# A change to a kernel

A Trainium2 kernel in Tile. Each change is traced through the code before it is run; then its result is given, and at the end why.

## The inputs

From the reference program:

~~~python
D_MODEL = 1024
BATCH = 1
SEQ = 256
DEPTH = 2
DH = 64
QBLK = 128
NSA_HEADS = 8
NSA_GROUPS = 2
NSA_R = NSA_HEADS // NSA_GROUPS
L_CMP = 32
D_CMP = 16
CMP_HIDDEN = 128
L_SLC = 64
N_SEL = 8
WINDOW = 512
MLA_HEADS = 4
MLA_NOPE = 64
MLA_ROPE = 32
MLA_V = 64
MLA_Q_LORA = 384
MLA_KV_LORA = 128
ROPE_THETA = 10000.0
FOX_HEADS = 4
XA_HEADS = 4
MEM_LEN = 256
D_FF = 4 * D_MODEL
T5_BUCKETS = 32
T5_MAX_DIST = 128
NSA_W = NSA_HEADS * DH
NSA_KV = NSA_GROUPS * DH
MLA_W = MLA_HEADS * MLA_V
FOX_W = FOX_HEADS * DH
XA_W = XA_HEADS * DH
IN_SIZES = (NSA_W, NSA_KV, NSA_KV, NSA_KV, NSA_KV, NSA_KV, NSA_KV, 3 * NSA_HEADS,
            MLA_Q_LORA, MLA_KV_LORA, MLA_ROPE,
            FOX_W, FOX_W, FOX_W, FOX_HEADS)
N_IN = sum(IN_SIZES)
DN_ALPHA = (2 * DEPTH) ** 0.25
DN_BETA = (8 * DEPTH) ** -0.25
LN_EPS = 1e-5
RMS_EPS = 1e-6
NEG = -1e30
FORCE = 1e4
kernel_name = 'hybrid_nsa_mla_fox_block'
_drawn_inputs = setup_inputs
def setup_inputs(seed: int = 0) -> dict:
    key = jax.random.key(seed)
    ks = jax.random.split(key, 32)
    L = DEPTH
    def dense(k, shape, fan_in, scale=1.0):
        return jax.random.normal(k, shape, jnp.float32) * (scale * fan_in ** -0.5)
    def normal(k, shape, scale=1.0):
        return jax.random.normal(k, shape, jnp.float32) * scale
    return {
        'x': normal(ks[0], (BATCH, SEQ, D_MODEL)),
        'mem': normal(ks[1], (BATCH, MEM_LEN, D_MODEL)),
        'w_in': dense(ks[2], (L, D_MODEL, N_IN), D_MODEL),
        'cmp_pe': normal(ks[3], (L, 2, L_CMP, DH), 0.1),
        'cmp_w1': dense(ks[4], (L, 2, L_CMP * DH, CMP_HIDDEN), L_CMP * DH),
        'cmp_w2': dense(ks[5], (L, 2, CMP_HIDDEN, DH), CMP_HIDDEN),
        't5_table': normal(ks[6], (T5_BUCKETS, NSA_HEADS), 0.5),
        'mla_q_norm': 1.0 + normal(ks[7], (L, MLA_Q_LORA), 0.02),
        'mla_w_uq': dense(ks[8], (L, MLA_Q_LORA, MLA_HEADS * (MLA_NOPE + MLA_ROPE)), MLA_Q_LORA),
        'mla_kv_norm': 1.0 + normal(ks[9], (L, MLA_KV_LORA), 0.02),
        'mla_w_ukv': dense(ks[10], (L, MLA_KV_LORA, MLA_HEADS * (MLA_NOPE + MLA_V)), MLA_KV_LORA),
        'fox_b_f': jax.random.uniform(ks[11], (L, FOX_HEADS), jnp.float32, 1.0, 6.0),
        'w_gate': dense(ks[12], (L, D_MODEL, 3 * D_MODEL), D_MODEL),
        'w_br_nsa': dense(ks[13], (L, NSA_W, D_MODEL), NSA_W),
        'w_br_mla': dense(ks[14], (L, MLA_W, D_MODEL), MLA_W),
        'w_br_fox': dense(ks[15], (L, FOX_W, D_MODEL), FOX_W),
        'w_mix_out': dense(ks[16], (L, D_MODEL, D_MODEL), D_MODEL, DN_BETA),
        'xa_w_q': dense(ks[17], (L, D_MODEL, XA_W), D_MODEL),
        'xa_w_kv': dense(ks[18], (L, D_MODEL, 2 * XA_W), D_MODEL),
        'xa_w_o': dense(ks[19], (L, XA_W, D_MODEL), XA_W, DN_BETA),
        'mlp_w_up': dense(ks[20], (L, D_MODEL, D_FF), D_MODEL),
        'mlp_w_down': dense(ks[21], (L, D_FF, D_MODEL), D_FF, DN_BETA),
        'ln_g': 1.0 + normal(ks[22], (L, 3, D_MODEL), 0.02),
        'ln_b': normal(ks[23], (L, 3, D_MODEL), 0.02),
    }
def setup_inputs(seed=0):
    import zlib
    import numpy as np
    out = dict(_drawn_inputs(seed))
    spreads = {}
    factors = {'cmp_pe': 7.34, 'mla_q_norm': 8.0, 'mla_kv_norm': 8.0}
    for name, (base, spread) in spreads.items():
        noise = np.random.default_rng([zlib.crc32(name.encode()), seed]).standard_normal(out[name].shape)
        drawn = base * np.exp(spread * noise) if base else spread * noise
        out[name] = __import__('jax').numpy.asarray(drawn.astype(out[name].dtype))
    for name, factor in factors.items():
        out[name] = (out[name] * factor).astype(out[name].dtype)
    return out
~~~

## The kernel

This version passes the check below. Parts that the changes do not touch are left out, as marked.

~~~python
import math
from contextlib import ExitStack
import numpy as np
import concourse.bass as bass
import concourse.tile as tile
from concourse import mybir
F32 = mybir.dt.float32
F32R = mybir.dt.float32r
AF = mybir.ActivationFunctionType
OP = mybir.AluOpType
AX = mybir.AxisListType
PSUM = bass.MemoryType.PSUM
S = 256
D = 1024
L = 2
P = 128
KT = D // P
NFF = 32
NEG = -1e30
ALPHA = (2 * L) ** 0.25
HP = 1
SPL = 512
RAW = 5
WP = 6
RW = 528
RW0 = 271
WW = 400
SIZES = (512, 128, 128, 128, 128, 128, 128, 24, 384, 128, 32, 256, 256, 256, 4)
OFF = np.concatenate([[0], np.cumsum(SIZES)])
(C_NQ, C_KC, C_VC, C_KS, C_VS, C_KW, C_VW, C_GATE, C_CQ, C_CKV, C_KR, C_FQ, C_FK, C_FV, C_FF) = [int(o) for o in OFF[:-1]]
def stream_groups():
    per = [("t1", 2), ("t1", 2), ("misc", 1), ("fq", 2), ("fk", 2), ("t2", 2), ("t2", 2), ("uq", 2),
           ("nq", 2), ("nq", 2), ("nk", 2), ("ncv", 2), ("w1", 2), ("w1", 2)]
# ... lines 34 to 43 left out
def f_units(w, cols):
    k = w.shape[0] // P
    out = []
    for c in cols:
        sub = w[:, c] if not isinstance(c, slice) else w[:, c]
        out.append(sub.reshape(k, P, P).transpose(1, 0, 2).reshape(P, k * P))
    return out
def t_units(w, per):
    k = w.shape[0] // P
    a = w.reshape(k // per, per, P, w.shape[1]).transpose(0, 2, 1, 3)
    return [u.reshape(P, -1) for u in a]
# ... lines 55 to 125 left out
def shape_consts():
# ... lines 127 to 142 left out
    ident = np.eye(P, dtype=f)
# ... lines 144 to 146 left out
    bd = ((k[:, None] % 64) // 16 == np.arange(4)[None, :]).astype(f)
    c["cst"] = np.concatenate([ident, tri, mask, valid, bd], 1).astype(f)
    return c
K_ID, K_TRI, K_MASK, K_VAL, K_BD, K_END = 0, 128, 384, 640, 642, 646
class Halves:
    def __init__(self, tiles):
        self.tiles = tiles
    def __getitem__(self, i):
        return self.tiles[i[1] // 4][:, i[1] % 4, i[2]]
def r(ap):
    return ap.bitcast(F32)
class Kernel:
    def __init__(self, tc, a, out, scratch):
        self.tc, self.nc, self.a, self.out, self.scr = tc, tc.nc, a, out, scratch
        self.groups = [(l, n, k) for l in range(L) for n, k in stream_groups()]
        self.offs = np.concatenate([[0], np.cumsum([k for _, _, k in self.groups])])
        self.loaded, self.split = {}, {}
        self.gi = 0
    def load(self, i):
        if i >= len(self.groups) or i in self.loaded:
            return
        n = self.groups[i][2]
        src = self.a["wst"]
        self.loaded[i] = []
        for k in range(n):
            t = self.raw.tile([P, 1024], F32, name="raw", tag="raw")
            self.nc.sync.dma_start(t, bass.AP(
                tensor=src.tensor, offset=src.offset + (int(self.offs[i]) + k) * P * 1024, ap=[[1024, P], [1, 1024]]))
            self.loaded[i].append(t)
    def split_group(self, i):
        if i >= len(self.groups) or i in self.split:
            return
        self.load(i)
        res = []
        for src in self.loaded[i]:
            if self.groups[i][1] in self.IN_PAGES:
                hi, lo = self.page([P, 1024], F32R, "phi"), self.page([P, 1024], F32R, "plo")
            else:
                hi = self.wp.tile([P, 1024], F32R, name="whi", tag="whi")
                lo = self.wp.tile([P, 1024], F32R, name="wlo", tag="wlo")
            for c in range(0, 1024, SPL):
                h = hi[:, c:c + SPL]
                self.nc.scalar.activation(h, src[:, c:c + SPL], AF.Copy)
                self.nc.vector.tensor_sub(lo[:, c:c + SPL], src[:, c:c + SPL], r(h))
            if self.groups[i][1] == "mem":
                hi, lo = (v.rearrange("p (k t) -> p k t", k=4) for v in (hi, lo))
            res.append((hi, lo))
        self.split[i] = res
    AHEAD_LOAD = 4
    IN_PAGES = ("ut", "t1", "mem")
    AHEAD_SPLIT = 1
    def take(self, name, ahead=None):
        i = self.gi
        assert self.groups[i][1] == name, (self.groups[i], name)
        for j in range(i, i + self.AHEAD_LOAD + 1):
            self.load(j)
        n = self.AHEAD_SPLIT if ahead is None else ahead
        for j in range(i, len(self.groups)):
            paged = self.groups[j][1] in self.IN_PAGES and ahead is None
            if j > i and not paged:
                n -= 1
                if n < 0:
                    break
            self.split_group(j)
        self.gi += 1
        return self.split[i]
    def bank(self, tag, shape):
        return self.ps.tile(shape, F32, name=tag, tag=tag)
    def mm3(self, out, pairs, first=True, last=True):
        mm = self.nc.tensor.matmul
        n = len(pairs)
        for ps, (i, j) in enumerate(((0, 0), (1, 0), (0, 1))):
            for k, (a, b) in enumerate(pairs):
                mm(out, a[i], b[j], start=first and ps == 0 and k == 0,
                   stop=last and ps == 2 and k == n - 1)
    def f_tile(self, out, unit, xT, kt=KT, off=0, cols=P):
        self.mm3(out, [(tuple(u[:, off + k * P:off + k * P + cols] for u in unit),
                        tuple(x[:, k, :] for x in xT)) for k in range(kt)])
    def f_pair(self, name, xT):
        ps = self.bank("mm", [P, 2, S])
        for i, u in enumerate(self.take(name)):
            self.f_tile(ps[:, i, :], u, xT)
        return ps
    def to_hilo(self, hi, lo, src, scale=None):
        nc = self.nc
        if scale is None:
            nc.scalar.activation(hi, src, AF.Copy)
            nc.vector.tensor_sub(lo, src, r(hi))
        else:
            nc.scalar.activation(hi, src, AF.Copy, scale=scale)
            nc.vector.scalar_tensor_tensor(lo, src, scale, r(hi), op0=OP.mult, op1=OP.subtract)
    def page(self, shape, dt, name):
        return self.pg.tile(shape, dt, name=name, tag="pg")
    def half(self, shape, dt, name):
        return self.pg.tile(shape, dt, name=name, tag="hp", bufs=self.NHALF)
    NPAGE = 13
    NHALF = 6
    def first_loads(self):
        nc, c, a = self.nc, self.consts, self.a
        self.xhi = c.tile([P, KT, S], F32R, name="xhi")
        self.xlo = c.tile([P, KT, S], F32R, name="xlo")
        for i in range(4):
            xt = self.half([P, 2, S], F32, "xt")
            nc.sync.dma_start(xt, a["xT"][:, 2 * i:2 * i + 2, :])
            if i % 2 == 0:
                self.load(i // 2)
            ks = slice(2 * i, 2 * i + 2)
            self.to_hilo(self.xhi[:, ks, :], self.xlo[:, ks, :], xt)
            if i % 2 == 0:
                self.split_group(i // 2)
        self.mhalf = c.tile([P, 1], F32, name="mhalf")
        nc.vector.memset(self.mhalf, -0.5)
        self.load(2)
        self.cst = c.tile([P, K_END], F32, name="cst")
        nc.sync.dma_start(self.cst, a["cst"])
        self.ident = self.cst[:, K_ID:K_ID + P]
        self.tri = self.cst[:, K_TRI:K_TRI + 2 * P]
        self.cmask = self.cst[:, K_MASK:K_MASK + 2 * P]
        self.rope_k = c.tile([P, S], F32, name="ropek")
        nc.sync.dma_start(self.rope_k, bass.AP(tensor=a["rope"].tensor, offset=a["rope"].offset, ap=[[0, 2], [S, 64], [1, S]]))
    def bias_tables(self):
        nc, c, a = self.nc, self.consts, self.a
        oh = self.page([33, RW], F32, "oh")
        nc.sync.dma_start(oh, a["oh"])
        t5 = c.tile([33, 8], F32, name="t5")
# ... lines 272 to 274 left out
        for i in range(2):
            ps = self.bank("S", [P, 512])
            nc.tensor.matmul(ps[0:8, 0:264], t5, oh[:, 264 * i:264 * i + 264], start=True, stop=True)
            nc.scalar.activation(rs[:, 264 * i:264 * i + 264], ps[0:8, 0:264], AF.Copy)
        nc.sync.dma_start(self.scr, rs)
    def bias_tables2(self):
        nc, c, a = self.nc, self.consts, self.a
        self.biasq = c.tile([P, 8, S], F32, name="biasq")
        self.biasc = c.tile([P, 2, 8, 16], F32, name="biasc")
        for q in range(4):
            wk = self.page([P, 2, WW], F32, "wskew")
            nc.sync.dma_start(wk, bass.AP(tensor=self.scr.tensor, offset=self.scr.offset + 2 * q * RW,
                                          ap=[[1, P], [RW, 2], [1, WW]]))
            def back(first, *ap):
                return bass.AP(tensor=wk.tensor, offset=wk.offset + first, ap=[list(wk.ap[0])] + [list(v) for v in ap])
            nc.scalar.activation(self.biasq[:, 2 * q:2 * q + 2, :], back(RW0 + P, [WW, 2], [-1, S]), AF.Copy)
            for qb in range(2):
                nc.scalar.activation(self.biasc[:, qb, 2 * q:2 * q + 2, :], back(RW0 - 31 + P * qb, [WW, 2], [-16, 16]), AF.Copy)
        self.xtok = c.tile([P, 2, D], F32, name="xtok")
        nc.sync.dma_start(self.xtok, a["xtok"])
    def layer_consts(self, l):
        nc, a, s = self.nc, self.a, self.small
        self.nrm = s.tile([P, 4], F32, name="nrm", tag="nrm")
        nc.sync.dma_start(self.nrm, a["nrm"][l])
        self.bf = s.tile([P, 4], F32, name="bfox", tag="bfox")
        b = a["bf"]
        nc.sync.dma_start(self.bf, bass.AP(tensor=b.tensor, offset=b.offset + 4 * l, ap=[[0, P], [1, 4]]))
        self.pe = s.tile([P, 2, 2, 16], F32, name="pe", tag="pe")
        nc.sync.dma_start(self.pe, a["pe"][l])
        self.w2 = s.tile([P, 192], F32, name="w2", tag="w2")
        nc.sync.dma_start(self.w2, a["w2"][l])
    def ln_consts(self, l, i):
        nc = self.nc
        res = []
        for n in ("lng", "lnb"):
            t = self.page([P, D], F32, n)
            s = self.a[n]
            nc.sync.dma_start(t, bass.AP(tensor=s.tensor, offset=s.offset + (3 * l + i) * D, ap=[[0, P], [1, D]]))
            res.append(t)
        return res
    def layer_norm(self, *args, **kw):
        with self.tc.high_priority(offset=HP):
            self.layer_norm_(*args, **kw)
    def layer_norm_(self, tb, accs, gb, final=False):
        nc, s = self.nc, self.small
        x = self.xtok[:, tb, :]
        mv = s.tile([P, 8], F32, name="mv", tag="mv", bufs=2)
        for i, ac in enumerate(accs):
            xs = x[:, 512 * i:512 * i + 512]
            nc.vector.scalar_tensor_tensor(xs, xs, ALPHA, ac, op0=OP.mult, op1=OP.add, accum_out=mv[:, i:i + 1])
        nc.vector.tensor_scalar(mv[:, 2:3], mv[:, 0:1], mv[:, 1:2], -1.0 / D, op0=OP.add, op1=OP.mult)
        sq = self.half([P, D], mybir.dt.bfloat16, "lnsq")
        nc.scalar.activation(sq, x, AF.Square, bias=mv[:, 2:3], accum_out=mv[:, 3:4])
        nc.vector.tensor_scalar(mv[:, 4:5], mv[:, 3:4], 1.0 / D, 1e-5, op0=OP.mult, op1=OP.add)
        nc.gpsimd.tensor_tensor(mv[:, 5:6], mv[:, 4:5], self.mhalf, op=OP.pow)
        zc = self.page([P, D], F32, "lnz")
        for i in range(2):
            c = slice(512 * i, 512 * i + 512)
            nc.vector.scalar_tensor_tensor(zc[:, c], x[:, c], mv[:, 2:3], gb[0][:, c], op0=OP.add, op1=OP.mult)
        for i in range(2):
            c = slice(512 * i, 512 * i + 512)
            nc.vector.scalar_tensor_tensor(x[:, c], zc[:, c], mv[:, 5:6], gb[1][:, c], op0=OP.mult, op1=OP.add)
            if final:
                nc.sync.dma_start(self.out[tb * P:(tb + 1) * P, c], x[:, c])
                continue
            ps = self.bank("T", [P, 4, P])
            for k in range(4):
                nc.tensor.transpose(ps[:, k, :], x[:, 512 * i + k * P:512 * i + (k + 1) * P], self.ident)
            ds = (slice(None), slice(4 * i, 4 * i + 4), slice(tb * P, (tb + 1) * P))
            self.to_hilo(self.xhi[ds], self.xlo[ds], ps)
    def probs(self, p_ap, s_ap, bias, sums, nmax):
        nc = self.nc
        t = self.sp.tile([P, 256], F32, name="sb", tag="sb")
        n = s_ap.shape[-1]
        nc.vector.tensor_tensor_reduce(out=t[:, :n], in0=s_ap, in1=bias, scale=-1.0, scalar=3e38,
                                       op0=OP.add, op1=OP.min, accum_out=nmax)
        nc.scalar.activation(p_ap, t[:, :n], AF.Exp, bias=nmax, scale=-1.0, accum_out=sums)
    def attend4(self, qk, bias, v, kbs, o):
        self.weigh(self.soften(qk, bias, kbs), v, kbs, o)
    def soften(self, qk, bias, kbs):
        nc = self.nc
        nk = P * len(kbs)
        sm = self.small.tile([P, 4], F32, name="sm", tag="sm", bufs=4)
        nm = self.small.tile([P, 4], F32, name="nm", tag="nm", bufs=4)
        ptiles = []
        for j in range(2):
            ps = self.bank("S", [P, 2, S])
            pt = self.pp.tile([P, 2, S], F32, name="P", tag="P", bufs=5)
            for i in range(2):
                qk(ps[:, i, :nk], 2 * i + j)
            if bias is None:
                nc.vector.tensor_reduce(out=nm[:, 2 * j:2 * j + 2], in_=ps[:, :, :nk], axis=AX.X, op=OP.max, negate=True)
            for i in range(2):
                c = 2 * j + i
# ... lines 369 to 374 left out
        rc = self.small.tile([P, 4], F32, name="rc", tag="rc", bufs=4)
        nc.vector.reciprocal(rc, sm)
        for c in range(4):
            pa = ptiles[c // 2][:, c % 2, :nk]
            nc.vector.tensor_scalar(pa, pa, rc[:, c:c + 1], None, op0=OP.mult)
        return ptiles
    def weigh(self, ptiles, v, kbs, o):
        nc = self.nc
        pTs = []
        for kb in kbs:
            tp = self.bank("T", [P, 4, P])
            for h in range(4):
                nc.tensor.transpose(tp[:, h, :], ptiles[h % 2][:, h // 2, kb * P:(kb + 1) * P], self.ident)
            pT = self.pp.tile([P, 4, P], F32, name="PT", tag="PT")
            nc.scalar.activation(pT, tp, AF.Copy)
            pTs.append(pT)
        for h in range(4):
            for kb in kbs:
                nc.tensor.matmul(o[64 * (h % 2):64 * (h % 2) + 64, h // 2, :], v(kb, h), pTs[kb][:, h, :],
                                 start=kb == kbs[0], stop=kb == kbs[-1])
    def t_chunk(self, us, acc, x, per, n, tb_outer=True):
        order = [(tb, k) for tb in range(2) for k in range(len(us))]
        if not tb_outer:
            order.sort(key=lambda t: t[1])
        for tb, k in order:
            self.mm3(acc[tb], [(tuple(y[:, per * k + i, tb * P:(tb + 1) * P] for y in x),
                                tuple(z[:, n * i:n * i + n] for z in us[k])) for i in range(per)],
                     first=k == 0, last=k == len(us) - 1)
    def mixer(self, l):
# ... lines 404 to 413 left out
        ss = s.tile([P, 2, 2], F32, name="ss", tag="ss")
        rs = s.tile([P, 2, 2], F32, name="rs2", tag="rs2")
        sq = self.half([P, 512], F32, "sq")
        for tb in range(2):
            nc.scalar.activation(sq[:, :384], acc[tb][:, :384], AF.Square, scale=384.0 ** -0.5, accum_out=ss[:, tb, 0:1])
            nc.scalar.activation(sq[:, 384:], acc[tb][:, 384:], AF.Square, scale=128.0 ** -0.5, accum_out=ss[:, tb, 1:2])
            nc.vector.tensor_scalar(ss[:, tb, :], ss[:, tb, :], 1e-6, None, op0=OP.add)
            nc.gpsimd.tensor_tensor(rs[:, tb, :], ss[:, tb, :], self.mhalf.to_broadcast([P, 2]), op=OP.pow)
            nc.vector.tensor_scalar(ccn[:, tb, :384], acc[tb][:, :384], rs[:, tb, 0:1], None, op0=OP.mult)
            nc.vector.tensor_scalar(ccn[:, tb, 384:], acc[tb][:, 384:], rs[:, tb, 1:2], None, op0=OP.mult)
        ps = self.bank("mm", [P, 512])
        self.f_tile(ps[:, :S], self.take("misc")[0], x)
        msc = self.sp.tile([28, S], F32, name="msc", tag="msc", bufs=1)
        nc.vector.tensor_copy(msc, ps[0:28, :S])
        kro = self.half([P, 2, S], F32, "kro")
        nc.vector.tensor_mul(kro[64:96, 0, :], ps[64:96, :S], self.rope_k[64:96, :])
        nc.vector.tensor_mul(kro[64:96, 1, :], ps[96:128, :S], self.rope_k[96:128, :])
        mq = self.page([96, 4, S], F32, "mq")
        mk = self.page([96, 4, S], F32, "mk")
        nc.vector.tensor_add(mk[64:96, 0, :], kro[64:96, 0, :], kro[64:96, 1, :])
        nc.vector.tensor_copy(mk[64:96, 1:4, :], mk[64:96, 0:1, :].to_broadcast([32, 3, S]))
        chi = self.page([P, 4, S], F32R, "chi")
        clo = self.page([P, 4, S], F32R, "clo")
        for i in range(2):
            tp = self.bank("T", [P, 2, S])
            for k in range(2):
                for tb in range(2):
                    nc.tensor.transpose(tp[:, k, tb * P:(tb + 1) * P], ccn[:, tb, (2 * i + k) * P:(2 * i + k + 1) * P], self.ident)
            for k in range(2):
                kk = 2 * i + k
                w = self.nrm[:, kk:kk + 1]
                nc.scalar.activation(chi[:, kk, :], tp[:, k, :], AF.Copy, scale=w)
                nc.vector.scalar_tensor_tensor(clo[:, kk, :], tp[:, k, :], w, r(chi[:, kk, :]), op0=OP.mult, op1=OP.subtract)
        c = (chi, clo)
        if l == 0:
            self.bias_tables()
        fqk = self.page([P, 2, 2, S], F32, "fqk")
        nc.scalar.activation(fqk[:, 0], self.f_pair("fq", x), AF.Copy, scale=0.125)
        nc.scalar.activation(fqk[:, 1], self.f_pair("fk", x), AF.Copy)
        tp = self.bank("T", [P, 2, 64])
        for tb in range(2):
            nc.tensor.transpose(tp[:, tb, :28], msc[:, tb * P:(tb + 1) * P], self.ident[0:28, 0:28])
        gt = s.tile([P, 2, 8, 3], F32, name="gt", tag="gt")
        nc.scalar.activation(gt, tp[:, :, 0:24].rearrange("p t (h b) -> p t h b", b=3), AF.Tanh, scale=0.5)
        nc.vector.tensor_scalar(gt, gt, 1.0, 0.5, op0=OP.add, op1=OP.mult)
        for tb in range(2):
            nc.vector.tensor_scalar(gt[:, tb, :, 0], gt[:, tb, :, 0], self.cst[:, K_VAL + tb:K_VAL + tb + 1], None, op0=OP.mult)
        z = s.tile([P, 8, 8], F32, name="z", tag="z")
        zz, na, uu, t2, q2, acs, nlf = [z[:, i, :] for i in range(7)]
        nc.vector.tensor_tensor(zz.rearrange("p (t h) -> p t h", t=2), tp[:, :, 24:28],
                                self.bf[:, None, :].to_broadcast([P, 2, 4]), op=OP.add)
        nc.vector.tensor_scalar(na, zz, -1.0, None, op0=OP.mult)
        nc.vector.tensor_tensor(uu, zz, na, op=OP.min)
        nc.scalar.activation(uu, uu, AF.Exp)
# ... lines 468 to 470 left out
        nc.vector.tensor_mul(q2, t2, t2)
        nc.vector.tensor_scalar(acs, q2, 2.0 / 15, 2.0 / 13, op0=OP.mult, op1=OP.add)
        for k in (11, 9, 7, 5, 3, 1):
            nc.vector.tensor_mul(acs, acs, q2)
# ... lines 475 to 481 left out
        nv = self.page([P, 2, 2, 2, 2, 64], F32R, "nv")
        fv = self.half([P, 2, 256], F32, "fv")
        for tb in range(2):
            src = acc[tb][:, 0:256].rearrange("p (b g d) -> p b g d", b=2, g=2)
            self.to_hilo(nv[:, tb, :, :, 0, :], nv[:, tb, :, :, 1, :], src)
            nc.scalar.activation(fv[:, tb, :], acc[tb][:, 256:512], AF.Copy)
        tq = self.bank("T", [P, 2, 4])
        nc.tensor.matmul(tq[:, 0, :], self.tri[:, :P], nlf[:, 0:4], start=True, stop=True)
        nc.tensor.matmul(tq[:, 1, :], self.tri[:, P:], nlf[:, 0:4], start=True, stop=False)
        nc.tensor.matmul(tq[:, 1, :], self.tri[:, :P], nlf[:, 4:8], start=False, stop=True)
        cq = s.tile([P, 2, 4], F32, name="cq", tag="cq")
        nc.vector.tensor_copy(cq, tq)
        fb1 = self.page([P, 4, S], F32, "fb1")
        fb0 = self.half([P, 4, P], F32, "fb0")
        for j in range(2):
            tk = self.bank("T", [P, 2, S])
            for i in range(2):
                h = 2 * j + i
                nc.tensor.matmul(tk[:, i, :], nlf[:, h:h + 1].to_broadcast([P, P]), self.tri, start=True, stop=False)
                nc.tensor.matmul(tk[:, i, P:], nlf[:, 4 + h:5 + h].to_broadcast([P, P]), self.tri[:, :P], start=False, stop=True)
            for i in range(2):
                h = 2 * j + i
                nc.vector.scalar_tensor_tensor(fb1[:, h, :], tk[:, i, :], cq[:, 1, h:h + 1], self.cmask, op0=OP.subtract, op1=OP.add)
                nc.vector.scalar_tensor_tensor(fb0[:, h, :], tk[:, i, :P], cq[:, 0, h:h + 1], self.cmask[:, P:], op0=OP.subtract, op1=OP.add)
        uu_ = self.take("uq")
        def wcol(off, n):
            return tuple(t[:, off % 1024:off % 1024 + n] for t in uu_[off // 1024])
        qs = 96.0 ** -0.5
        for j in range(2):
            ps = self.bank("mm", [P, 2, S])
            for i in range(2):
                h = 2 * j + i
                self.mm3(ps[:, i, :], [(wcol((k * 4 + h) * P, P), tuple(y[:, k, :] for y in c)) for k in range(3)])
            nc.scalar.activation(mq[0:64, 2 * j:2 * j + 2, :], ps[0:64], AF.Copy, scale=qs)
            qro = self.page([P, 2, 2, S], F32, "qro")
            nc.vector.scalar_tensor_tensor(qro[64:96, 0], ps[64:96], qs, self.rope_k[64:96, None, :].to_broadcast([32, 2, S]),
                                           op0=OP.mult, op1=OP.mult)
            nc.vector.scalar_tensor_tensor(qro[64:96, 1], ps[96:128], qs, self.rope_k[96:128, None, :].to_broadcast([32, 2, S]),
                                           op0=OP.mult, op1=OP.mult)
            nc.vector.tensor_add(mq[64:96, 2 * j:2 * j + 2, :], qro[64:96, 0], qro[64:96, 1])
        ckv = tuple(y[:, 3, :] for y in c)
        for j in range(2):
            ps = self.bank("mm", [P, 2, S])
            for i in range(2):
                h = 2 * j + i
                self.mm3(ps[0:64, i, :], [(wcol(1536 + 64 * h, 64), ckv)])
            nc.scalar.activation(mk[0:64, 2 * j:2 * j + 2, :], ps[0:64], AF.Copy)
        mv = self.half([P, 2, 256], F32, "mv")
        ps = self.bank("mm", [P, 2, 256])
        for tb in range(2):
            self.mm3(ps[:, tb, :], [(tuple(y[:, 3, tb * P:(tb + 1) * P] for y in c), wcol(1792, 256))])
        nc.scalar.activation(mv, ps, AF.Copy)
        ofm_hi = self.page([P, 2, 2, S], F32R, "ofmhi")
        ofm_lo = self.page([P, 2, 2, S], F32R, "ofmlo")
        def fox_qk(qb):
            def f(ps, h):
                p = slice(64 * (h % 2), 64 * (h % 2) + 64)
                nc.tensor.matmul(ps, fqk[p, 0, h // 2, qb * P:(qb + 1) * P], fqk[p, 1, h // 2, :ps.shape[-1]], start=True, stop=True)
            return f
        def mla_qk(qb):
            def f(ps, h):
                nc.tensor.matmul(ps, mq[:, h, qb * P:(qb + 1) * P], mk[:, h, :ps.shape[-1]], start=True, stop=True)
            return f
        def fox(qb):
            fb = (lambda h: fb0[:, h, :]) if qb == 0 else (lambda h: fb1[:, h, :])
            o = self.bank("O", [P, 2, P])
            self.attend4(fox_qk(qb), fb, lambda kb, h: fv[:, kb, 64 * h:64 * h + 64], list(range(qb + 1)), o)
            t = slice(qb * P, (qb + 1) * P)
            self.to_hilo(ofm_hi[:, 1, :, t], ofm_lo[:, 1, :, t], o)
        def mla(qb):
            mb = self.cmask[:, P:] if qb == 0 else self.cmask
            o = self.bank("O", [P, 2, P])
            self.attend4(mla_qk(qb), lambda h: mb, lambda kb, h: mv[:, kb, 64 * h:64 * h + 64], list(range(qb + 1)), o)
            t = slice(qb * P, (qb + 1) * P)
            self.to_hilo(ofm_hi[:, 0, :, t], ofm_lo[:, 0, :, t], o)
        ofm = (ofm_hi, ofm_lo)
        nq = [self.page([P, 2, 2, S], F32R, f"nq{i}") for i in range(2)]
        for i in range(2):
            ps = self.f_pair("nq", x)
            fox(i)
            for g in range(2):
                a, b = slice(64 * g, 64 * g + 64), slice(64 - 64 * g, 128 - 64 * g)
                nc.scalar.activation(nq[i][a, :, g, :], ps[a], AF.Copy, scale=0.125)
                nc.vector.scalar_tensor_tensor(nq[i][b, :, g, :], ps[a], 0.125, r(nq[i][a, :, g, :]), op0=OP.mult, op1=OP.subtract)
        nkh = self.page([P, 2, 2, S], F32R, "nkh")
        nkl = self.half([P, 2, S], F32R, "nkl")
        ps = self.f_pair("nk", x)
        mla(0)
        for g in range(2):
            a, b = slice(64 * g, 64 * g + 64), slice(64 - 64 * g, 128 - 64 * g)
            nc.scalar.activation(nkh[a, g], ps[a], AF.Copy)
            nc.scalar.activation(nkh[b, g], ps[a], AF.Copy)
            nc.vector.tensor_sub(nkl[a], ps[a], r(nkh[a, g]))
        def nq_of(g, j, qb):
            return nq[j // 2][:, j % 2, g, qb * P:(qb + 1) * P]
        ps = self.f_pair("ncv", x)
        mla(1)
        xw = self.page([P, 2, 16, 2, 16], F32, "xw")
        xc = [self.page([P, 8, 2, 2, 32], F32R, "xc") for _ in range(2)]
        nc.gpsimd.memset(xw[:, :, :, :, 15:16], 0.0)
        for i in range(2):
            for g in range(2):
                for par in range(2):
                    src = ps[64 * g:64 * g + 64, i, :]
                    src = bass.AP(tensor=src.tensor, offset=src.offset + par, ap=[list(src.ap[0]), [2, 16], [16, 15]])
                    pe = self.pe[64 * g:64 * g + 64, i, par, :]
                    nc.vector.tensor_tensor(xw[64 * par:64 * par + 64, i, :, g, 0:15], src,
                                            pe[:, :, None].to_broadcast([64, 16, 15]), op=OP.add)
            for j in range(2):
                self.to_hilo(xc[j][:, :, i, 0, :], xc[j][:, :, i, 1, :], xw[:, i, 8 * j:8 * j + 8].rearrange("p k g c -> p k (g c)"))
        us = self.take("w1") + self.take("w1")
        ps = self.bank("T", [P, 2, P])
        for z in range(2):
            for k in range(16):
                nc.tensor.matmul(ps, xc[k // 8][:, k % 8].rearrange("p i z c -> p (i z c)"), us[k // 4][z][:, 256 * (k % 4):256 * (k % 4) + 256],
                                 start=z == 0 and k == 0, stop=z == 1 and k == 15)
        hs = s.tile([64, 4, P], F32, name="hs", tag="hs")
        hh, h2, h3, h4 = [hs[:, k, :] for k in range(4)]
        for i in range(2):
            ii = slice(32 * i, 32 * i + 32)
            nc.scalar.activation(h2[ii], ps[64 * i + 32:64 * i + 64, i, :], AF.Copy)
            nc.vector.tensor_add(hh[ii], ps[64 * i:64 * i + 32, i, :], h2[ii])
        nc.vector.tensor_mul(h2, hh, hh)
        nc.vector.tensor_scalar(h2, h2, 0.044715, 1.0, op0=OP.mult, op1=OP.add)
        nc.vector.tensor_mul(h2, h2, hh)
        nc.scalar.activation(h3, h2, AF.Tanh, scale=math.sqrt(2.0 / math.pi))
        nc.vector.scalar_tensor_tensor(h4, h3, 1.0, hh, op0=OP.add, op1=OP.mult)
        tp = self.bank("T", [P, 64])
        nc.tensor.transpose(tp, h4, self.ident[0:64, 0:64])
        geT = s.tile([P, 64], F32, name="geT", tag="geT")
        nc.vector.tensor_copy(geT, tp)
        ge = [geT[:, 0:32], geT[:, 32:64]]
        ps = self.bank("T", [P, 512])
        nc.tensor.matmul(ps[:, 0:32], self.w2[:, 0:128], ge[0], start=True, stop=True)
        kch = s.tile([P, 32], F32R, name="kch", tag="kch")
        kcl = s.tile([P, 32], F32R, name="kcl", tag="kcl")
        self.to_hilo(kch, kcl, ps[:, 0:32], scale=0.5)
        ps = self.bank("T", [P, 512])
        gdm = s.tile([P, 2, 4, 16], F32, name="gdm", tag="gdm")
        nc.vector.tensor_copy(gdm, ge[1].rearrange("p (g c) -> p g c", g=2)[:, :, None, :].to_broadcast([P, 2, 4, 16]))
        nc.tensor.matmul(ps[:, 0:64], gdm.rearrange("p g h c -> p (g h c)"), self.w2[:, 128:192], start=True, stop=True)
        vbd = s.tile([P, 4, 64], F32, name="vbd", tag="vbd")
        for j in range(4):
            nc.vector.tensor_scalar(vbd[:, j, :], ps[:, 0:64], self.cst[:, K_BD + j:K_BD + j + 1], 0.5, op0=OP.mult, op1=OP.mult)
        if l == 0:
            self.bias_tables2()
        pc = self.sp.tile([P, 16, 16], F32, name="pc", tag="pc", bufs=1)
        mc = s.tile([P, 16], F32, name="mc", tag="mc")
        for g in range(2):
            ps = self.bank("S", [P, 2, 4, 16])
            p = slice(64 * g, 64 * g + 64)
            for qb in range(2):
                for j in range(4):
                    c = slice(16 * g, 16 * g + 16)
                    nc.tensor.matmul(ps[:, qb, j, :], nq_of(g, j, qb), kch[:, c], start=True, stop=False)
                    nc.tensor.matmul(ps[:, qb, j, :], nq_of(g, j, qb)[p], kcl[p, c], start=False, stop=True)
            nc.vector.tensor_add(pc.rearrange("p (q h) c -> p q h c", q=2)[:, :, 4 * g:4 * g + 4, :], ps,
                                 self.biasc[:, :, 4 * g:4 * g + 4, :])
        nc.vector.tensor_reduce(out=mc, in_=pc, axis=AX.X, op=OP.max)
        nc.vector.tensor_sub(pc, pc, mc[:, :, None].to_broadcast([P, 16, 16]))
        nc.scalar.activation(pc, pc, AF.Exp)
        nc.vector.tensor_reduce(out=mc, in_=pc, axis=AX.X, op=OP.add)
        nc.vector.reciprocal(mc, mc)
        nc.vector.tensor_mul(mc, mc, gt.rearrange("p t h b -> p (t h) b")[:, :, 0])
        nc.vector.tensor_mul(pc, pc, mc[:, :, None].to_broadcast([P, 16, 16]))
        tp = self.bank("T", [P, 2, P])
        for qb in range(2):
            nc.tensor.transpose(tp[:, qb, :], pc[:, 8 * qb:8 * qb + 8, :].rearrange("p h c -> p (h c)"), self.ident)
        pcT = self.sp.tile([P, 2, P], F32, name="pcT", tag="pcT", bufs=1)
        nc.scalar.activation(pcT, tp, AF.Copy)
        on_hi = self.page([P, 4, S], F32R, "onhi")
        on_lo = self.page([P, 4, S], F32R, "onlo")
        oraws = {}
        def nsa(qb, g):
            nkey = P * (qb + 1)
            if g == 0:
                oraws[qb] = self.half([P, 4, P], F32, "oraw")
            oraw = oraws[qb]
            gp = slice(64 * g, 64 * g + 64)
            o = self.bank("O", [P, 4, P])
            sm = s.tile([P, 4, 2], F32, name="sm2", tag="sm2", bufs=2)
            nm = s.tile([P, 4, 2], F32, name="nm2", tag="nm2", bufs=2)
            pts = []
            for j in range(4):
                h = 4 * g + j
                ps = self.bank("S", [P, 2, S])
                pt = self.pp.tile([P, 2, S], F32, name="P", tag="P", bufs=5)
                q = nq_of(g, j, qb)
                nc.tensor.matmul(ps[:, :, :nkey], q, nkh[:, g, :, :nkey], start=True, stop=False)
                nc.tensor.matmul(ps[:, :, :nkey], q[gp], nkl[gp, :, :nkey], start=False, stop=True)
                for b in range(2):
                    self.probs(pt[:, b, :nkey], ps[:, b, :nkey], self.biasq[:, h, S - nkey:], sm[:, j, b:b + 1], nm[:, j, b:b + 1])
                pts.append(pt)
            rc = s.tile([P, 4, 2], F32, name="rc2", tag="rc2", bufs=2)
            nc.vector.reciprocal(rc, sm)
            nc.vector.tensor_mul(rc, rc, gt[:, qb, 4 * g:4 * g + 4, 1:3])
            for j in range(4):
                for b in range(2):
                    pa = pts[j][:, b, :nkey]
                    nc.vector.tensor_scalar(pa, pa, rc[:, j, b:b + 1], None, op0=OP.mult)
            for b in range(2):
                for kb in range(qb + 1):
                    tp = self.bank("T", [P, 4, P])
                    for j in range(4):
                        nc.tensor.transpose(tp[:, j, :], pts[j][:, b, kb * P:(kb + 1) * P], self.ident)
                    ph = self.pp.tile([P, 4, P], F32R, name="PT", tag="PT")
                    pl = self.pp.tile([P, 4, P], F32R, name="PL", tag="PL")
                    self.to_hilo(ph, pl, tp)
                    v = nv[:, kb, b, g].rearrange("p z d -> p (z d)")
                    nc.tensor.matmul(o, v, ph, start=b == 0 and kb == 0, stop=False, skip_group_check=True)
                    nc.tensor.matmul(o, v, pl, start=False, stop=False, skip_group_check=True)
            for j in range(4):
                nc.tensor.matmul(o[0:64, j, :], vbd[gp, j, :], pcT[gp, qb, :], start=False, stop=True, skip_group_check=True)
            ot = self.half([P, 4, P], F32, "ot")
            nc.scalar.activation(ot[gp], o[64:128], AF.Copy)
            nc.vector.tensor_add(oraw[gp], o[0:64], ot[gp])
            if g == 0:
                return
            qs_ = (slice(None), slice(None), slice(qb * P, (qb + 1) * P))
            self.to_hilo(on_hi[qs_], on_lo[qs_], oraw)
        on = (on_hi, on_lo)
        ac = [self.page([P, 4, S], F32, f"ac{i}") for i in range(2)]
        for jp in range(4):
            th = []
            for i in range(2):
                ps = self.f_pair("gmf", x)
                t = self.sp.tile([P, 2, S], F32, name="tg", tag="tg", bufs=3)
                nc.scalar.activation(t, ps, AF.Tanh, scale=0.5)
                th.append(t)
            nsa(*divmod(jp, 2))
            u = self.take("brmf")[0]
            for i in range(2):
# ... lines 714 to 718 left out
                t = th[i]
                nc.vector.scalar_tensor_tensor(t, t, 1.0, ps, op0=OP.add, op1=OP.mult)
                nc.vector.tensor_add(ac[j // 4][:, j % 4, :], t[:, 0, :], t[:, 1, :])
        gn = [self.page([P, 4, S], F32, f"gn{i}") for i in range(2)]
        for jp in range(4):
            nc.scalar.activation(gn[jp // 2][:, 2 * (jp % 2):2 * (jp % 2) + 2, :], self.f_pair("gn", x), AF.Tanh, scale=0.5)
        mg = [[self.page([P, 4, S], F32R, f"mg{i}{k}") for i in range(2)] for k in range(2)]
        us = None
        for jp in range(4):
# ... lines 728 to 731 left out
            for i in range(2):
                self.f_tile(ps[:, i, :], u, on, kt=4, off=512 * i)
            sl = (slice(None), slice(2 * (jp % 2), 2 * (jp % 2) + 2), slice(None))
            g_, a_ = gn[jp // 2][sl], ac[jp // 2][sl]
            nc.vector.scalar_tensor_tensor(g_, g_, 1.0, ps, op0=OP.add, op1=OP.mult)
            nc.vector.tensor_add(g_, g_, a_)
            self.to_hilo(mg[0][jp // 2][sl], mg[1][jp // 2][sl], g_, scale=0.5)
        gb = self.ln_consts(l, 0)
        acc = [[None, None], [None, None]]
# ... lines 741 to 750 left out
    def cross(self, l):
# ... lines 752 to 754 left out
        m = tuple(Halves([mt[0][z], mt[1][z]]) for z in range(2))
        kx = self.half([P, 2, S], F32, "kx")
        nc.scalar.activation(kx, self.f_pair("xk", m), AF.Copy)
        us = self.take("xq")
        qx = self.half([P, 2, 2, P], F32, "qx")
        pss = [self.bank("mm", [P, 256]) for _ in range(2)]
        self.t_chunk(us, pss, x, 4, 256)
        pts = []
        for tb in range(2):
            qt = self.half([P, 256], F32, "qt")
            with self.tc.high_priority(offset=HP):
                nc.scalar.activation(qt, pss[tb], AF.Copy, scale=0.125)
                tp = self.bank("T", [P, 2, P])
                for k in range(2):
                    nc.tensor.transpose(tp[:, k, :], qt[:, k * P:(k + 1) * P], self.ident)
                nc.scalar.activation(qx[:, tb], tp, AF.Copy)
            def qk(ps, h):
                p = slice(64 * (h % 2), 64 * (h % 2) + 64)
                nc.tensor.matmul(ps, qx[p, tb, h // 2, :], kx[p, h // 2, :], start=True, stop=True)
            with self.tc.high_priority(offset=HP):
                pts.append(self.soften(qk, None, [0, 1]))
        vx = self.half([P, 2, 256], F32, "vx")
        ps = self.bank("mm", [P, 2, 256])
        self.t_chunk(self.take("xv"), [ps[:, tb, :] for tb in range(2)], m, 4, 256)
        nc.scalar.activation(vx, ps, AF.Copy)
        gb = self.ln_consts(l, 1)
        us = self.take("xo")
        accs, heads = [], []
        def out_proj(qb):
            acc = []
            for ch in range(2):
                acc.append(self.bank("mm" if qb == 0 else "S", [P, 512]))
                self.mm3(acc[ch], [(tuple(heads[qb][:, z, k, :] for z in range(2)),
                                    tuple(t[:, 512 * ch:512 * ch + 512] for t in us[k])) for k in range(2)])
            accs.append(acc)
        for qb in range(2):
            o = self.bank("O", [P, 2, P])
            oh = self.half([P, 2, 2, P], F32R, "oxh")
            with self.tc.high_priority(offset=HP):
                self.weigh(pts[qb], lambda kb, h: vx[:, kb, 64 * h:64 * h + 64], [0, 1], o)
                self.to_hilo(oh[:, 0], oh[:, 1], o)
            heads.append(oh)
            if qb == 0:
# ... lines 798 to 801 left out
    def mlp(self, l):
# ... lines 803 to 807 left out
        for p in range(2):
            hs[p] = (self.half([P, 2, S], F32R, "hh"), self.half([P, 2, S], F32R, "hl"))
        self.t_chunk(us, up, x, 2, 512)
        for tb in range(2):
            t = self.sp.tile([P, 512], F32, name="tg", tag="tg", bufs=3)
            nc.scalar.activation(t, up[tb], AF.Relu)
            nc.vector.tensor_mul(t, t, t)
            tp = self.bank("T", [P, 4, P])
            for k in range(4):
                nc.tensor.transpose(tp[:, k, :], t[:, k * P:(k + 1) * P], self.ident)
            for p in range(2):
                self.to_hilo(hs[p][0][:, :, tb * P:(tb + 1) * P], hs[p][1][:, :, tb * P:(tb + 1) * P], tp[:, 2 * p:2 * p + 2, :])
        acc = [[self.bank("S" if tb == 0 else "O", [P, 512]) for ch in range(2)] for tb in range(2)]
        gb = self.ln_consts(l, 2)
        def down(pairs):
            us = [u for p in pairs for u in self.take("dn")]
            if len(pairs) == 1:
                order = [(tb, ch, i) for i in range(2) for tb in range(2) for ch in range(2)]
            else:
                order = [(tb, ch, i) for tb in range(2) for ch in range(2) for i in range(2 * len(pairs))]
            for tb, ch, i in order:
                p, k = pairs[i // 2], i % 2
                self.mm3(acc[tb][ch], [(tuple(y[:, k, tb * P:(tb + 1) * P] for y in hs[p]),
                                        tuple(t[:, 512 * ch:512 * ch + 512] for t in us[i]))],
                         first=p == 0 and k == 0, last=p == 15 and k == 1)
        for p in range(2, 16):
            ps = self.f_pair("up", x)
            t = self.sp.tile([P, 2, S], F32, name="tg", tag="tg", bufs=3)
            nc.scalar.activation(t, ps, AF.Relu)
            nc.vector.tensor_mul(t, t, t)
            hs[p] = (self.half([P, 2, S], F32R, "hh"), self.half([P, 2, S], F32R, "hl"))
            self.to_hilo(*hs[p], t)
            down([p - 2])
        down([14, 15])
        for tb in range(2):
            self.layer_norm(tb, acc[tb], gb, final=l == L - 1)
    def run(self):
        tc = self.tc
        with ExitStack() as es:
            en = es.enter_context
            self.consts = en(tc.tile_pool(name="consts", bufs=1))
            self.small = en(tc.tile_pool(name="small", bufs=1))
            self.raw = en(tc.tile_pool(name="raw", bufs=RAW))
            self.wp = en(tc.tile_pool(name="wp", bufs=WP))
            self.pg = en(tc.tile_pool(name="pg", bufs=self.NPAGE))
            self.sp = en(tc.tile_pool(name="sp", bufs=3))
            self.pp = en(tc.tile_pool(name="pp", bufs=2))
            self.ps = en(tc.tile_pool(name="ps", bufs=2, space=PSUM))
# ... lines 856 to 860 left out
def build(nc, arrays):
    aps = {k: nc.dram_tensor(f"in_{k}_dram", v.shape, F32, kind="ExternalInput").ap() for k, v in arrays.items()}
    out = nc.dram_tensor("out_0_dram", (1, S, D), F32, kind="ExternalOutput").ap()
    scr = nc.dram_tensor("bias_scratch", (8, RW), F32, kind="Internal").ap()
    with tile.TileContext(nc) as tc:
        Kernel(tc, aps, out[0], scr).run()
def kernel(**inputs):
    import concourse.bacc as bacc
    from concourse.bass_utils import run_bass_kernel_spmd
    arrays = lay_out(inputs)
    nc = bacc.Bacc("TRN2", target_bir_lowering=False, num_devices=1)
    build(nc, arrays)
    res = run_bass_kernel_spmd(nc, [{f"in_{k}_dram": v for k, v in arrays.items()}], core_ids=[0])
    return res.results[0]["out_0_dram"]
~~~

## The check

Each version is built for the chip and then run in the instruction-level simulator with its race detector on. The run must end, and the outputs must be finite and agree with the reference within bounds. A version can fail by a data race, a semaphore race, a deadlock, NaN or inf, wrong values, a read of memory that it has not written, or a refusal by the build. The simulator fills memory that was never written with NaN and refuses most reads of bytes that still belong to an earlier tile. Tile gives a tile its slot at its first write; tiles of one tag take their slots in the order in which the code first writes them, while other ready work may be reordered; a deadlock over slots is found when the kernel is built.

## Change 1, to the kernel above

~~~diff
--- before.py
+++ after.py
@@ -589,6 +589,12 @@
                                             pe[:, :, None].to_broadcast([64, 16, 15]), op=OP.add)
             for j in range(2):
                 self.to_hilo(xc[j][:, :, i, 0, :], xc[j][:, :, i, 1, :], xw[:, i, 8 * j:8 * j + 8].rearrange("p k g c -> p k (g c)"))
+        kbh = self.half([P, 2, 4, 64], F32R, "kbh")
+        kbl = self.half([P, 2, 4, 64], F32R, "kbl")
+        def kblk(t, g):
+            return bass.AP(tensor=t.tensor, offset=t.offset + 256 * g, ap=[list(t.ap[0]), [80, 4], [1, 16]])
+        for t in (kbh, kbl):
+            nc.gpsimd.memset(r(t), 0.0)
         us = self.take("w1") + self.take("w1")
         ps = self.bank("T", [P, 2, P])
         for z in range(2):
@@ -613,9 +619,11 @@
         ge = [geT[:, 0:32], geT[:, 32:64]]
         ps = self.bank("T", [P, 512])
         nc.tensor.matmul(ps[:, 0:32], self.w2[:, 0:128], ge[0], start=True, stop=True)
-        kch = s.tile([P, 32], F32R, name="kch", tag="kch")
-        kcl = s.tile([P, 32], F32R, name="kcl", tag="kcl")
-        self.to_hilo(kch, kcl, ps[:, 0:32], scale=0.5)
+        for g in range(2):
+            gp = slice(64 * g, 64 * g + 64)
+            src = ps[:, None, 16 * g:16 * g + 16].to_broadcast([P, 4, 16])
+            nc.scalar.activation(kblk(kbh, g), src, AF.Copy, scale=0.5)
+            nc.vector.scalar_tensor_tensor(kblk(kbl[gp], g), src[gp], 0.5, r(kblk(kbh[gp], g)), op0=OP.mult, op1=OP.subtract)
         ps = self.bank("T", [P, 512])
         gdm = s.tile([P, 2, 4, 16], F32, name="gdm", tag="gdm")
         nc.vector.tensor_copy(gdm, ge[1].rearrange("p (g c) -> p g c", g=2)[:, :, None, :].to_broadcast([P, 2, 4, 16]))
@@ -627,16 +635,20 @@
             self.bias_tables2()
         pc = self.sp.tile([P, 16, 16], F32, name="pc", tag="pc", bufs=1)
         mc = s.tile([P, 16], F32, name="mc", tag="mc")
+        ps = self.bank("S", [P, 2, S])
         for g in range(2):
-            ps = self.bank("S", [P, 2, 4, 16])
-            p = slice(64 * g, 64 * g + 64)
-            for qb in range(2):
-                for j in range(4):
-                    c = slice(16 * g, 16 * g + 16)
-                    nc.tensor.matmul(ps[:, qb, j, :], nq_of(g, j, qb), kch[:, c], start=True, stop=False)
-                    nc.tensor.matmul(ps[:, qb, j, :], nq_of(g, j, qb)[p], kcl[p, c], start=False, stop=True)
-            nc.vector.tensor_add(pc.rearrange("p (q h) c -> p q h c", q=2)[:, :, 4 * g:4 * g + 4, :], ps,
-                                 self.biasc[:, :, 4 * g:4 * g + 4, :])
+            for j in range(4):
+                nc.tensor.matmul(ps[0:64, g, :], kbh[:, g, j, :], nq[j // 2][:, j % 2, g, :], start=j == 0, stop=False)
+            for j in range(4):
+                nc.tensor.matmul(ps[0:64, g, :], kbl[:, g, j, :], nq[j // 2][:, j % 2, g, :], start=False, stop=j == 3)
+        sT = self.half([64, 2, S], F32, "sT")
+        nc.scalar.activation(sT, ps[0:64], AF.Copy)
+        tp = self.bank("T", [P, 2, 2, 64])
+        for qb in range(2):
+            for g in range(2):
+                nc.tensor.transpose(tp[:, qb, g, :], sT[:, g, qb * P:(qb + 1) * P], self.ident[0:64, 0:64])
+        nc.vector.tensor_add(pc.rearrange("p h c -> p (h c)"), tp.rearrange("p q g n -> p (q g n)"),
+                             self.biasc.rearrange("p q h c -> p (q h c)"))
         nc.vector.tensor_reduce(out=mc, in_=pc, axis=AX.X, op=OP.max)
         nc.vector.tensor_sub(pc, pc, mc[:, :, None].to_broadcast([P, 16, 16]))
         nc.scalar.activation(pc, pc, AF.Exp)
~~~

### Trace

1. The hunks.
- Hunk 1 adds `kbh`, `kbl` (`self.half`, tag "hp", 6 slots, [128, 2, 4, 64] F32R, 2048 B per partition), the helper `kblk`, and two GpSimd memsets to 0 through the fp32 view `r(t)`.
- Hunk 2 removes `kch`, `kcl`. Per g, ScalarE writes `kblk(kbh, g)` and VectorE writes `kblk(kbl[gp], g)`, both from the "T" bank `ps[:, 0:32]` through a broadcast read.
- Hunk 3 replaces two "S" tiles by one [128, 2, 256], adds 16 matmuls with F32R operands into `ps[0:64, g, :]`, a tile `sT` ("hp", [64, 2, 256]), a "T" tile [128, 2, 2, 64] with 4 transposes, and one `tensor_add` into `pc`.

2. Do the `kblk` addresses stay on the diagonal? The pattern is `offset + 256*g, [[part], [80, 4], [1, 16]]`. Block j starts at 256g + 80j = 256g + 64j + 16j, which is [g, j, 16j:16j+16]. For g=0 the starts are 0, 80, 160, 240, ending at 255. For g=1 they are 256 to 496, ending at 511, the last element of the 512-element row. So `kbh[:, g, j, :]` is a [128, 64] matrix with the keys in columns 16j..16j+15. `kbl[gp]` carries its partition start in `t.offset` and a count of 64 in `t.ap[0]`, so partitions come from dim 0 only. No access leaves its row.

3. Who writes the rest? `nc.gpsimd.memset(r(t), 0.0)` covers all 512 elements on 128 partitions of both tiles before the block writes in program order, and Tile tracks that overlap. The operand is in SBUF, which GpSimd may write. The off-diagonal columns and the partitions of `kbl` outside `gp` read as 0, so the matmuls meet no unwritten byte. The source `ps[:, 16g:16g+16]` lies within the 32 columns that `matmul(ps[:, 0:32], ...)` writes on 128 partitions.

4. The dtype of the writer. In the printed code every F32R tile that feeds a matmul is written as F32R (`to_hilo`), and `r()` appears only on reads. The memset is the first write through an fp32 view into a tile that TensorE reads as F32R. `xw`, the other memset target, is F32. Does the build reject a matmul operand with an fp32 producer? The Trainium skill does not say. The value 0 is the same bit pattern in both views, so values are unaffected. This stays an open risk of refusal that the printed lines cannot settle.

5. The arithmetic. `nq[i][a, :, g, :]` holds q hi on partitions a = 64g..64g+63, and `nq[i][b, :, g, :]` holds q lo on the other half. The old code computed nqᵀ·kch over 128 partitions plus `nq[p]`ᵀ·`kcl[p]`. The new stationary `kbh` block is 0.5·`ps[:, 16g:16g+16]` on all 128 partitions, the same as `kch[:, c]`. `kbl` is the residue on `gp` and zero on the half where q lo sits, which equals the old restriction to p. Output row 16j + c sums only block j, since the other three stationaries are zero in that column. The three terms match those of the old code.

6. PSUM flags. `ps` is [128, 2, 256] fp32, 2048 B, one bank. For g=0, j=0 has `start=True` on columns 0..255, partitions 0..63, and seven matmuls accumulate, the last with stop. For g=1, `start=True` falls on columns 256..511 of the same bank and quadrants. The Trainium skill, "PSUM — Partial Sum Buffer", states that such a first matmul clears the written-bits of the bank but not the data, and that matmuls start and complete in program order. All 8 matmuls of g=0 overlap one region, so they stay chained. Both groups become ready on writes made in g order. After g=0 is finished, cleared bits do no harm, because `sT` reads data only. All 16 matmuls use K=128 from partition 0, one row tile, so the two row tiles of the old `[p]` matmuls are gone. Output partitions start at 0 with M=64 and N=256.

7. Transposes and layout. `sT[:, g, qb*128:(qb+1)*128]` is [64, 128] with `ident[0:64, 0:64]`, giving [128, 64], the form of the `h4` transpose, in fp32 into fp32 PSUM. `tp` is 256 fp32 = 1024 B in one bank, and all four blocks are written. Its flat index is 128qb + 64g + 16j + c. The `biasc` index is 128q + 16h + c with h = 4g + j, which agrees. `pc` has row 8q + h, which also agrees. The add has one PSUM input and one SBUF input, both from partition 0, and `biasc` is filled by `bias_tables2` earlier at l == 0.

8. The new VectorE op at g=1. `src[64:128]` is in PSUM, while `r(kbh[64:128])` and the output start at partition 64. There is one SBUF tensor input, so the different-quadrant hang condition of the Trainium skill, "VectorE: DVE Perf Modes", is not met. ScalarE and VectorE read the same bank, and Tile serializes that pair. The removed block had no hand-written waits.

9. Do six "hp" slots suffice? Tiles of the tag in `mixer` up to `nsa`, in order of first write, with last use:
- `sq`: ends in the norm loop.
- `kro`: ends at the `mk` add.
- `fv`, `fb0`: end in `fox(1)` and `fox(0)`.
- `mv`: ends in `mla(1)`.
- `nkl`: lives to `nsa(1, 1)`.
- `kbh`, `kbl`, `sT`: new.
- `ot`, `oraw`: written in `nsa`.

Every reader of `sq`, `kro`, `fv`, `fb0` and `mv` precedes the memsets in program order. At the memsets only `nkl` must remain, giving 3 of 6. At `sT`, after the last reads of `kbh` and `kbl`, the live set is `nkl`, `sT`, 2 of 6. All three new tiles end before `pc` is formed. Then `nsa` holds `nkl`, `oraw`, `ot` as before. The memsets have no inputs and may be scheduled early, yet they follow `nkl` in tag order. At worst `fv`, `fb0`, `mv`, `nkl`, `kbh`, `kbl` are live together, exactly 6, and the attention steps that free the first three need no further "hp" slot. Mixer lines 404–413 and 475–481 are left out, and any tile of this tag there is uncounted. The printed lines show no cycle.

10. PSUM slots and space. "S" is used once instead of twice. The extra "T" tile follows the `vbd` bank, whose readers do not depend on it, and is released by the add before the `pcT` transposes. The new tiles are 2048 B, the size of existing halves such as `kro`, so the tag does not grow, and `kch`, `kcl` free space.

11. Weighing. Indices, flags, values and slot counts close on the printed lines. The riskiest new access is the matmul read of the whole of `kbh[:, g, j, :]` and `kbl[:, g, j, :]`, of which only diagonal blocks get keys. It is closed by `nc.gpsimd.memset(r(t), 0.0)`. The remaining doubt is step 4, a possible refusal of the fp32 write into an F32R operand, then a slot cycle through unseen lines. Neither is shown, so the forecast is a pass, with refusal by the build as the first alternative.

Verdict before the run: it passes the check (chance of passing: 62 in 100).

### Result

The version passed the check.

## Why change 1 passed

A near version failed with a data race:

~~~text
PsumBankConflict: PSUM bank conflict (core 0): PE WRITE(S_1295) and the earlier PE WRITE(S_1295) both use PSUM bank 4, partitions 0-31, and nothing orders them: the earlier instruction is PE instruction #688 and engine PE is only synchronized with PE instructions through #679. PSUM collision: two Tensor Engine matmuls from different row tiles (stationary operands at SBUF partitions 0 and 64, tiling mode 64x128) write the same PSUM bank quadrant (partitions 0-63 and 0-63) without ordering. The PE array runs different row tiles of one tiling mode concurrently; on trn2 this is NRT error 1004 (PSUM_COLLISION) at 4 or more fp32 columns per matmul and silently wrong sums at 1-2 columns.
[cut]
~~~

From that version to this one:

~~~diff
--- before.py
+++ after.py
@@ -621,5 +621,8 @@
         nc.tensor.matmul(ps[:, 0:32], self.w2[:, 0:128], ge[0], start=True, stop=True)
         for g in range(2):
-            self.to_hilo(kblk(kbh, g), kblk(kbl, g), ps[:, None, 16 * g:16 * g + 16].to_broadcast([P, 4, 16]), scale=0.5)
+            gp = slice(64 * g, 64 * g + 64)
+            src = ps[:, None, 16 * g:16 * g + 16].to_broadcast([P, 4, 16])
+            nc.scalar.activation(kblk(kbh, g), src, AF.Copy, scale=0.5)
+            nc.vector.scalar_tensor_tensor(kblk(kbl[gp], g), src[gp], 0.5, r(kblk(kbh[gp], g)), op0=OP.mult, op1=OP.subtract)
         ps = self.bank("T", [P, 512])
         gdm = s.tile([P, 2, 4, 16], F32, name="gdm", tag="gdm")
@@ -635,9 +638,8 @@
         ps = self.bank("S", [P, 2, S])
         for g in range(2):
-            gp = slice(64 * g, 64 * g + 64)
             for j in range(4):
                 nc.tensor.matmul(ps[0:64, g, :], kbh[:, g, j, :], nq[j // 2][:, j % 2, g, :], start=j == 0, stop=False)
             for j in range(4):
-                nc.tensor.matmul(ps[0:64, g, :], kbl[gp, g, j, :], nq[j // 2][gp, j % 2, g, :], start=False, stop=j == 3)
+                nc.tensor.matmul(ps[0:64, g, :], kbl[:, g, j, :], nq[j // 2][:, j % 2, g, :], start=False, stop=j == 3)
         sT = self.half([64, 2, S], F32, "sT")
         nc.scalar.activation(sT, ps[0:64], AF.Copy)
~~~

The weak spot is `ps = self.bank("S", [P, 2, S])`, now outside the `g` loop. Both groups write `ps[0:64, g, :]`: one 2048 B bank, partitions 0–63.

The near version issued `kbl[gp, g, j, :]` against `nq[j // 2][gp, j % 2, g, :]`, so K=64 from partition 0 for g=0 and from partition 64 for g=1. Its message names stationary operands at partitions 0 and 64 writing one bank unordered. The pair is likely a g=0 and a g=1 `kbl` matmul.

The rule is in the message and in the Trainium skill, "PSUM — Partial Sum Buffer", which agree: different row tiles of one tiling mode must not write one bank quadrant at once. At 256 columns that is error 1004.

This version issues `kbl[:, g, j, :]` against `nq[j // 2][:, j % 2, g, :]`. All 16 matmuls have K=128 from partition 0, which is one row tile. `nc.gpsimd.memset(r(t), 0.0)` leaves `kbl` zero outside `gp`, so the wider contraction adds nothing and reads no unwritten byte.

The kernel before the change also had sliced matmuls, `kcl[p, c]`. There `self.bank("S", [P, 2, 4, 16])` sat inside the `g` loop, so each row tile had its own tile. A run on the chip: not run.

The trace in hindsight. The forecast was right. Step 6 decided it: "All 16 matmuls use K=128 from partition 0, one row tile". Step 11 ranked the zero fill above this risk.

Step 4 is false in "`xw`, the other memset target": `nc.vector.memset(self.mhalf, -0.5)` is one more, also F32. Its "(`to_hilo`)" is too narrow: the weight tiles of `split_group`, `chi`, `nq` and `nkh` are written by direct engine calls, though also as F32R.

Step 6 inferred the order of the two accumulation groups from "ready on writes made in g order", which is a guess. The pass shows this build's order is sound. Step 9 left the left-out mixer lines uncounted.

The result settles two doubts: the build accepts the memset through `r(t)` into F32R matmul operands, and six "hp" slots give no cycle.

To carry over. When a change merges per-group PSUM tiles into one bank, list the start partition and K of every matmul that writes it. K=64 operands at partitions 0 and 64 in one tiling mode that write the same quadrant of it with nothing ordering them collide; a zero-filled K=128 operand or a separate tile per group avoids this.
